# A change to a kernel

A Trainium2 kernel in Tile for eight cores. Each change is traced through the code before it is run; then its result is given, and at the end why.

## The inputs

From the reference program:

~~~python
D_MODEL = 1024
BATCH = 1
SEQ = 512
DEPTH = 2
GRID_W = 64
CTX_LEN = 256
N_BRANCH = 3
BRANCH_W = D_MODEL // 2
CONV_K = 31
DN_HEADS = 4
DN_HEAD_K = BRANCH_W // DN_HEADS
DN_HEAD_V = BRANCH_W // DN_HEADS
DN_CHUNK = 64
SHORT_K = 3
DA_HEADS = 4
DA_HEAD = BRANCH_W // (2 * DA_HEADS)
ROPE_BASE = 10000.0
Q_BLOCK = 128
RMS_EPS = 1e-6
LN_EPS = 1e-5
IN_WIDTHS = (BRANCH_W, BRANCH_W, BRANCH_W,
             BRANCH_W, BRANCH_W, BRANCH_W, BRANCH_W,
             2 * DN_HEADS, 2 * DN_HEADS,
             BRANCH_W, BRANCH_W, BRANCH_W, BRANCH_W,
             N_BRANCH * D_MODEL)
IN_SPLITS = tuple(sum(IN_WIDTHS[:i + 1]) for i in range(len(IN_WIDTHS) - 1))
N_IN = sum(IN_WIDTHS)
kernel_name = 'hybrid_conv_deltanet_diffattn_prefix_dit'
_drawn_inputs = setup_float32
def setup_float32(seed: int = 0) -> dict:
    key = jax.random.key(0)
    ks = jax.random.split(key, 24)
    f32 = jnp.float32
    nrm = lambda k, shape, s: jax.random.normal(k, shape, f32) * s
    dt = jnp.exp(jax.random.uniform(ks[11], (DEPTH, 2, DN_HEADS), f32, math.log(0.001), math.log(0.1)))
    return {
        'x': nrm(ks[0], (BATCH, SEQ, D_MODEL), 1.0),
        'c': nrm(ks[1], (BATCH, D_MODEL), 1.0),
        'ctx': nrm(ks[2], (BATCH, CTX_LEN, D_MODEL), 1.0),
        'c_ctx': nrm(ks[3], (D_MODEL,), 1.0),
        'w_ada': nrm(ks[4], (DEPTH, D_MODEL, 3 * D_MODEL), 0.5 * D_MODEL ** -0.5),
        'b_ada': nrm(ks[5], (DEPTH, 3 * D_MODEL), 0.01),
        'norm_g': 1.0 + nrm(ks[6], (DEPTH, D_MODEL), 0.02),
        'w_in': nrm(ks[7], (DEPTH, D_MODEL, N_IN), D_MODEL ** -0.5),
        'conv_w': nrm(ks[8], (DEPTH, CONV_K, BRANCH_W), CONV_K ** -0.5),
        'conv_b': nrm(ks[9], (DEPTH, BRANCH_W), 0.01),
        'conv_ln_g': 1.0 + nrm(ks[10], (DEPTH, BRANCH_W), 0.02),
        'conv_ln_b': nrm(ks[12], (DEPTH, BRANCH_W), 0.01),
        'dn_conv_w': nrm(ks[13], (DEPTH, SHORT_K, 3 * BRANCH_W), SHORT_K ** -0.5),
        'dn_a_log': jnp.log(jax.random.uniform(ks[14], (DEPTH, 2, DN_HEADS), f32, 1.0, 16.0)),
        'dn_dt_bias': dt + jnp.log(-jnp.expm1(-dt)),
        'dn_norm_g': 1.0 + nrm(ks[15], (DEPTH, DN_HEAD_V), 0.02),
        'da_q_norm_g': 1.0 + nrm(ks[16], (DEPTH, DA_HEAD), 0.02),
        'da_k_norm_g': 1.0 + nrm(ks[17], (DEPTH, DA_HEAD), 0.02),
        'da_lambda': nrm(ks[18], (DEPTH, 4, DA_HEAD), 0.1),
        'da_subln_g': 1.0 + nrm(ks[19], (DEPTH, 2 * DA_HEAD), 0.02),
        'w_branch': nrm(ks[20], (DEPTH, N_BRANCH, BRANCH_W, D_MODEL), BRANCH_W ** -0.5),
        'w_out': nrm(ks[21], (DEPTH, D_MODEL, D_MODEL), D_MODEL ** -0.5),
    }
def setup_float32(seed=0):
    import zlib
    import numpy as np
    out = dict(_drawn_inputs(seed))
    spreads = {}
    factors = {'b_ada': 5.97,
     'norm_g': 8.0,
     'conv_b': 8.0,
     'conv_ln_g': 8.0,
     'conv_ln_b': 8.0,
     'dn_norm_g': 8.0,
     'da_q_norm_g': 8.0,
     'da_k_norm_g': 8.0,
     'da_lambda': 4.456,
     'da_subln_g': 8.0}
    for name, (base, spread) in spreads.items():
        noise = np.random.default_rng([zlib.crc32(name.encode()), seed]).standard_normal(out[name].shape)
        drawn = base * np.exp(spread * noise) if base else spread * noise
        out[name] = jnp.asarray(drawn.astype(out[name].dtype))
    for name, factor in factors.items():
        out[name] = (out[name] * factor).astype(out[name].dtype)
    return out
def setup_inputs():
    return {k: jnp.asarray(v).astype(jnp.bfloat16) for k, v in setup_float32(0).items()}
~~~

## The kernel

This version passes the check below. Parts that the changes do not touch are left out, as marked.

~~~python
import math
import ml_dtypes
import numpy as np
import concourse.bass as bass
import concourse.tile as tile
from concourse import mybir
AF = mybir.ActivationFunctionType
ALU = mybir.AluOpType
F32 = mybir.dt.float32
BF = mybir.dt.bfloat16
H = mybir.dt.float16
I32 = mybir.dt.int32
LN2 = math.log(2.0)
P = 128
GROUP = [list(range(8))]
EPS = 1e-6
LN_EPS = 1e-5
BIG = -1.0e9
GS = ((0, 2, 256), (2, 4, 512))
PADOFF = (0, 258)
def input_shard_spec():
    ax = ("core_a", "core_b", "hbm")
    return {
        "x": (None, ax, None),
        "ctx": (None, ax, None),
        "w_ada": (None, None, ax),
        "b_ada": (None, ax),
    }
# ... lines 29 to 69 left out
def kernel(tc, ins, outs):
# ... lines 71 to 81 left out
    with st:
        cp = st.enter_context(tc.sbuf_pool(name="const", bufs=1))
        wp = st.enter_context(tc.sbuf_pool(name="weights", bufs=1))
        ap = st.enter_context(tc.sbuf_pool(name="acts", bufs=1))
        sp = st.enter_context(tc.sbuf_pool(name="small", bufs=2))
        pp = st.enter_context(tc.psum_pool(name="ps", bufs=2))
        def psum(name):
            return pp.tile([P, 512], F32, name=name, tag="ps")
        def psum2(name):
            return pp.tile([P, 512], F32, name=name, tag="pq")
        def psumb(name):
            return pp.tile([P, 512], F32, name=name, tag="po", bufs=2)
        def psumc(name):
            return pp.tile([P, 512], F32, name=name, tag="pc", bufs=2)
        def psum_bf(name, dt=BF):
            return pp.tile([P, 1024], dt, name=name, tag="pq")
        V, A, G = nc.vector, nc.scalar, nc.gpsimd
        xin = ap.tile([96, 1024], BF, name="xin", tag="e1")
        vr = cp.tile([38, P], BF, name="vr")
        cb = cp.tile([P, cb_np.shape[1]], BF, name="cb")
        wada0 = ap.tile([P, 8, 384], BF, name="wada0", tag="pT1")
# ... lines 103 to 116 left out
        def gated(dmas, after):
            for i in dmas:
                tc.add_manual_dep(
                    i.ins, after.ins.name,
                    mybir.DependencyInfo(mybir.DependencyClass.Sync, mybir.DependencyReason.DATA), reason="load later",
                )
        def load_win(l, names, d):
# ... lines 124 to 135 left out
            for name in names:
                ncols = sum(n for _, n in parts[name])
                t = wp.tile([P, 8, ncols], BF, name=f"w{name}{l}", tag=f"w{name}")
# ... lines 139 to 148 left out
        W = [{}, {}]
        load_win(0, ["dk"], W[0])
        dirc = cp.tile([P, 384], BF, name="dircs")
        nc.sync.dma_start(out=dirc[:], in_=dirc_d[bass.ds(sdir * 128, 128), :])
        tri, capP, capA = dirc[:, 0:128], dirc[:, 128:256], dirc[:, 256:384]
        pr1 = cp.tile([22, P], BF, name="pr1")
# ... lines 155 to 158 left out
        alog = cp.tile([P, 2, 16], BF, name="alog")
# ... lines 160 to 162 left out
        pr2 = cp.tile([100, 64], BF, name="pr2")
# ... lines 164 to 172 left out
        rope = cp.tile([P, 1024], F32, name="ropec")
        lamt = ap.tile([P, 2, 4, 64], BF, name="lamt", tag="oar")
        wada1 = [ap.tile([P, 4, 384], BF, name=f"wada1{i}", tag=("UW", "czr")[i]) for i in range(2)]
        def load_rest():
            ds_ = [nc.sync.dma_start(out=lamt[:], in_=ins["da_lambda"][:, :, :].flatten().partition_broadcast(P).rearrange("p (l a c) -> p l a c", l=2, a=4))]
            ds_ += load_win(0, ["dq", "dv", "qk"], W[0])
            ds_.append(nc.sync.dma_start(out=rope[:], in_=cs_d[:, :]))
            ds_ += load_win(0, ["av", "z", "vg", "ga"], W[0])
            for i in range(2):
                ds_.append(nc.sync.dma_start(out=wada1[i][:], in_=ins["w_ada"][1, 512 * i : 512 * i + 512].rearrange("(k p) n -> p k n", p=P)))
            return ds_
        def load_merge(l, after=None):
            d = {}
            dmas = []
            for n, nm in ((0, "wbc"), (2, "wba"), (1, "wbd")):
                t = wp.tile([P, 4, 1024], BF, name=f"{nm}{l}", tag=nm)
                dmas.append(nc.sync.dma_start(out=t[:], in_=ins["w_branch"][l, n].rearrange("(k p) n -> p k n", p=P)))
                d[nm] = t
            t = wp.tile([P, 8, 1024], BF, name=f"wo{l}", tag="wo")
# ... lines 192 to 196 left out
        warm = cp.tile([1, 1], F32, name="warm")
        V.memset(warm[:], 0.0)
        A.activation(warm[:], warm[:], AF.Exp)
        identf = cp.tile([P, P], F32, name="identf")
        V.tensor_copy(identf[:], ident)
        onesf = cp.tile([P, P], F32, name="onesf")
        G.memset(onesf[:], 1.0)
        ones = cp.tile([P, P], BF, name="ones")
        G.memset(ones[:], 1.0)
        ones_h = cp.tile([P, P], BF, name="ones_h")
        G.memset(ones_h[:], 1.0 / 128)
        ones_c = cp.tile([64, 64], BF, name="ones_c")
        G.memset(ones_c[:], 1.0 / 512)
        def rsq(dst, src, scale, eps, name, final=None):
            p, w = src.shape[0], src.shape[1]
            xv = sp.tile([p, w], F32, name=f"rx{name}", bufs=1)
            iv = sp.tile([p, w], I32, name=f"ri{name}", bufs=1)
            V.tensor_scalar(xv[:], src, scale, eps, ALU.mult, ALU.add)
            V.tensor_scalar(iv[:], xv[:].bitcast(I32), 1, None, ALU.logical_shift_right)
            V.tensor_scalar(dst.bitcast(I32), iv[:], -1, 0x5F3759DF, ALU.mult, ALU.add)
            t = iv[:].bitcast(F32)
            for it in range(2):
                V.tensor_tensor(t, dst, dst, ALU.mult)
                V.scalar_tensor_tensor(t, t, -0.5, xv[:], ALU.mult, ALU.mult)
                V.scalar_tensor_tensor(final if it == 1 and final is not None else dst, t, 1.5, dst, ALU.add, ALU.mult)
        def ln_refine(dst, w, n, name):
            e = sp.tile([P, n], F32, name=f"le{name}")
            d = sp.tile([P, n], F32, name=f"ld{name}")
            A.activation(e[:], dst, AF.Exp)
            V.tensor_tensor(d[:], w, e[:], ALU.add)
            V.reciprocal(d[:], d[:])
            V.tensor_tensor(e[:], w, e[:], ALU.subtract)
            V.tensor_tensor(e[:], e[:], d[:], ALU.mult)
            V.scalar_tensor_tensor(dst, e[:], 2.0, dst, ALU.mult, ALU.add)
        ps_v0 = psum_bf("ps_vr")
        nc.tensor.transpose(ps_v0[:, 0:38], vr[:], ident[0:38, 0:38])
        vc = cp.tile([P, 38], F32, name="vc")
# ... lines 234 to 237 left out
        cth = cp.tile([P, 2, 8], F32, name="cth")
        A.activation(cth[:], cvec, AF.Tanh, scale=0.5)
        cs = cp.tile([P, 2, 8], F32, name="cs")
        V.scalar_tensor_tensor(cs[:], cth[:], 1.0, cvec, ALU.add, ALU.mult)
        csb = cp.tile([P, 8, 4], H, name="csb")
# ... lines 243 to 246 left out
        def adaln(l, wsl):
            ps_a = psumc(f"ps_ada{l}")
            for j in range(3):
                o = j * 4
                for k in range(8):
                    nc.tensor.matmul(ps_a[:, o : o + 4], wsl(k, j), csb[:, k, :], start=k == 0, stop=k == 7)
            ada_s = cp.tile([P, 3, 2], F32, name=f"ada_s{l}")
            pav = ps_a[:, 0:12].rearrange("p (j w) -> p j w", j=3)
            V.tensor_tensor(ada_s[:], pav[:, :, 0:2], bada[:, l].unsqueeze(2).to_broadcast([P, 3, 2]), ALU.add)
            V.tensor_tensor(ada_s[:], pav[:, :, 2:4], ada_s[:], ALU.add)
            ada_r = cp.tile([P, 8, 6], F32, name=f"ada_r{l}")
            with tc.collective(replica_groups=GROUP, shared_outs=[ada_r[:]], sems=1) as cc:
                inc = cc.remote_dma_broadcast_einops(
                    ada_r[:], ada_s[:].rearrange("p j v -> p (j v)"), remote_sem=cc.sems[0], repeat="R p f -> S p R f"
                )
                cc.wait_inc(cc.sems[0], inc, acquire=[ada_r[:]])
            ada = cp.tile([P, 2, 24], F32, name=f"ada{l}")
            V.tensor_copy(
                ada[:].rearrange("p v (r j) -> p v r j", r=8), ada_r[:].rearrange("p r (j v) -> p v r j", j=3)
            )
            hA = cp.tile([P, 2, 8], F32, name=f"hA{l}")
            for v in range(2):
                V.scalar_tensor_tensor(hA[:, v, :], ada[:, v, 8:16], 1.0, normg[:, l], ALU.add, ALU.mult)
            return ada, hA
        ADA = [adaln(0, lambda k, j: wada0[:, k, j * 128 : (j + 1) * 128])]
        xres = cp.tile([96, 1024], F32, name="xres")
        G.tensor_copy(xres[:], xin[:])
        ss = cp.tile([96, 4], F32, name="ss")
        for half in range(2):
            junk = sp.tile([96, 512], BF, name="junk", bufs=1)
            A.activation(junk[:], xin[:, half * 512 : half * 512 + 512], AF.Square, accum_out=ss[:, half : half + 1])
        def params():
# ... lines 279 to 287 left out
            V.tensor_copy(cvbf[0:64, :], ps1[0:64, 98:100])
            V.tensor_copy(cvbf[64:128, :], ps1[0:64, 98:100])
            V.tensor_copy(lng[:].rearrange("p a l r -> p (a l r)"), ps1[0:64, 100:132])
            cwv = ps1[0:64, 32:94].rearrange("p (l k) -> p l k", l=2)
            for ei, eo, k0, n_, p0 in ((0, 0, 0, 16, 0), (1, 0, 1, 15, 0), (0, 1, 1, 15, 1), (1, 1, 0, 16, 0)):
                V.tensor_copy(cw[64 * ei : 64 * ei + 64, :, eo, p0 : p0 + n_], cwv[:, :, k0 : k0 + 2 * n_ - 1 : 2])
# ... lines 294 to 298 left out
        def lambdas():
            lamp = ap.tile([P, 4, 64], F32, name="lamp", tag="rb")
            lams = cp.tile([P, 4], F32, name="lams")
            lt = lamt[:].rearrange("p l (a b) c -> p (l a) b c", b=2)
            V.tensor_tensor(lamp[:], lt[:, :, 0, :], lt[:, :, 1, :], ALU.mult)
            V.tensor_reduce(lams[:], lamp[:], mybir.AxisListType.X, ALU.add)
            A.activation(lams[:], lams[:], AF.Exp)
            for l in range(2):
                V.tensor_tensor(neglam[:, l : l + 1], lams[:, 2 * l + 1 : 2 * l + 2], lams[:, 2 * l : 2 * l + 1], ALU.subtract)
                V.tensor_scalar(neglam[:, l : l + 1], neglam[:, l : l + 1], -lam_init[l], None, ALU.add)
        lam_init = [0.8 - 0.6 * math.exp(-0.3 * l) for l in range(2)]
        dnw = cp.tile([P, 18], BF, name="dnw")
        ogf = cp.tile([P, 2, 2], F32, name="ogf")
        qkgf = cp.tile([P, 2], F32, name="qkgf")
        cvbf = cp.tile([P, 2], F32, name="cvbf")
        lng = cp.tile([64, 2, 2, 8], BF, name="lng")
        cw = cp.tile([P, 2, 2, 16], BF, name="cw")
        G.memset(cw[:], 0.0)
        dtb = cp.tile([P, 2], F32, name="dtb")
        nega = cp.tile([P, 2], F32, name="nega")
        neglam = cp.tile([P, 2], F32, name="neglam")
        ident16 = cp.tile([P, P], H, name="ident16")
        rotf = cp.tile([P, P], F32, name="rotf")
        trif = cp.tile([P, P], F32, name="trif")
        def build_diag(l):
            dgs = cp.tile([P, 9, P], BF, name=f"dgs{l}", tag="dgs")
            dgc = cp.tile([P, 16, 128], BF, name=f"dgc{l}", tag="dgc")
# ... lines 326 to 339 left out
        ak = cp.tile([65, 768], H, name="ak")
        G.memset(ak[64:65, :], 64.0)
        pads = []
        for nm in ("k", "q", "v"):
            t = cp.tile([P, 772], H, name=f"pad_{nm}")
# ... lines 345 to 347 left out
        cpad = cp.tile([P, 256 + 512 + 64], H, name="cpad")
        G.memset(cpad[:], 0.0)
        Wb = W
        for l in range(2):
# ... lines 352 to 355 left out
            t0 = 32 if last else 0
            def tv(g):
                return slice(64, 96) if g == 0 else slice(0, 64)
            ada, hA = ADA[l]
            V.tensor_tensor(ss[:, 2:3], ss[:, 0:1], ss[:, 1:2], ALU.add)
            rx = sp.tile([96, 1], F32, name="rx")
            rsq(rx[:], ss[:, 2:3], 1.0 / 1024, EPS, "x")
            TN = (32, 64)
            hs = [[ap.tile([P, 4, TN[g]], H, name=f"hs{i}{g}") for g in range(2)] for i in range(2)]
            hT = [[ap.tile([P, 4, 8, TN[g]], H, name=f"hT{i}{g}") for g in range(2)] for i in range(2)]
            with tc.collective(replica_groups=GROUP, shared_outs=[t[:] for tt in hT for t in tt], sems=4) as cc:
                for i in range(2):
                    xsl = slice(512 * i, 512 * i + 512)
                    xn = ap.tile([96, 512], F32, name=f"xn{i}", tag=("t1", "t2")[i])
# ... lines 370 to 378 left out
                    for g in (1, 0):
                        v = 1 - g
                        hm = sp.tile([P, 4, TN[g]], F32, name=f"hm{g}", bufs=1)
# ... lines 382 to 398 left out
            def hmov(g, k):
                return hT[k // 4][g][:, k % 4].rearrange("p r t -> p (r t)")
            def proj(w, m0, m1, g, name, alloc=psum):
                if gate_mm[0] is not None:
                    with tc.issue_after(gate_mm[0].ins):
                        return proj_(w, m0, m1, g, name, alloc)
                return proj_(w, m0, m1, g, name, alloc)
            def proj_(w, m0, m1, g, name, alloc):
                ps = alloc(name)
                n = GS[g][2]
                for k in range(8):
                    first_mm = nc.tensor.matmul(
                        ps[0 : m1 - m0, 0:n], w[:, k, m0:m1], hmov(g, k), start=k == 0, stop=k == 7
                    )
                    mm_log.append(first_mm)
                return ps
            qkvT = {}
            cz_ps = {}
            bd = ap.tile([P, 768], F32, name="bd")
# ... lines 418 to 420 left out
            def dproj(nm, idx, g):
                if nm == "cz":
                    return proj(Wl["cz"], 0, 66, g, "ps_cz")
                return proj(Wl["d" + nm], 0, 128, g, f"ps_d{nm}")
            def dconv(nm, idx, g, ps):
                c0, nch, n = GS[g]
                if nm == "cz":
                    A.copy(bd[64:66, c0 * 128 : c0 * 128 + n], ps[64:66, 0:n])
                    if g in xg:
                        th = sp.tile([P, 512], H, name="th")
                        A.activation(th[0:64, 0:n], ps[0:64, 0:n], AF.Tanh, scale=0.5)
                        V.scalar_tensor_tensor(
                            czs[:, :, 1, tv(g)],
                            th[0:64, 0:n].rearrange("p (r t) -> p r t", r=8), 1.0,
                            ps[0:64, 0:n].rearrange("p (r t) -> p r t", r=8), ALU.add, ALU.mult,
                        )
                    return
                if nm not in qkvT:
                    qkvT[nm] = ap.tile([P, 768], H, name=f"d{nm}T")
# ... lines 440 to 448 left out
                th = sp.tile([P, 512], H, name="th")
                A.activation(th[:, 0:n], ps2[:, 0:n], AF.Tanh, scale=0.5)
                V.scalar_tensor_tensor(o[:, c0 * 128 : c0 * 128 + n], th[:, 0:n], 1.0, ps2[:, 0:n], ALU.add, ALU.mult)
            czs = ap.tile([64, 8, 2, tk], H, name=f"czs{l}", tag="czs")
            czr = ap.tile([64, 8, 2, tk], H, name=f"czr{l}", tag="czr")
# ... lines 454 to 478 left out
            sqk = ap.tile([P, 768], BF, name="sqk", tag="sqk")
            V.tensor_tensor(sqk[:], kT[:], kT[:], ALU.mult)
            sqq = ap.tile([P, 768], BF, name="sqq", tag="sqq")
# ... lines 482 to 491 left out
            zz = sp.tile([P, 2, 6], F32, name="zz")
# ... lines 493 to 495 left out
            az_ = sp.tile([P, 2, 6], F32, name="az_")
            V.scalar_tensor_tensor(az_[:], zz[:], -1.0, zz[:], ALU.mult, ALU.max)
            uu = sp.tile([P, 12], F32, name="uu")
            A.activation(uu[:], az_[:].rearrange("p a b -> p (a b)"), AF.Exp, scale=-1.0)
            wl = sp.tile([P, 24], F32, name="wl")
            yl = sp.tile([P, 24], F32, name="yl")
# ... lines 502 to 517 left out
            spl = sp.tile([P, 2, 6], F32, name="spl")
            V.scalar_tensor_tensor(spl[:], zz[:], 0.0, az_, ALU.max, ALU.add)
            gr = sp.tile([P, 3, 6], F32, name="gr")
# ... lines 521 to 523 left out
            grh = sp.tile([P, 3, 6], BF, name="grh")
            V.tensor_copy(grh[:], gr[:])
            grl = sp.tile([P, 3, 6], BF, name="grl")
# ... lines 527 to 530 left out
            cum = sp.tile([P, 2, 6], F32, name="cum")
            V.tensor_copy(cum[:], ps_cu[:, 0:12].rearrange("p (a c) -> p a c", a=2))
            colb = sp.tile([P, 6], F32, name="colb")
            V.scalar_tensor_tensor(colb[:], lr[:, 0:6], -0.5, cum[:, 0, :], ALU.mult, ALU.subtract)
            ex = sp.tile([P, 4, 6], F32, name="ex")
# ... lines 536 to 539 left out
            exs = sp.tile([P, 4, 6], F32, name="exs")
            A.activation(exs[:], ex[:], AF.Exp)
            UT = ap.tile([P, 6, P], H, name="UT", tag="UT")
            PT = ap.tile([P, 6, P], H, name="PT", tag="PT")
            qe = ap.tile([P, 768], H, name="qe", tag="qe")
            VK = ap.tile([P, 6, 256], H, name="VK", tag="xr")
            Kd = ap.tile([P, 6, P], H, name="Kd", tag="Kd")
# ... lines 547 to 559 left out
            for g in (0, 1):
# ... lines 561 to 563 left out
                dAe = ap.tile([P, 4, P], F32, name="dAe", tag="dA")
# ... lines 565 to 576 left out
                if g in xg:
                    ps_r1 = rows(g, 1, "ps_r1")
                    e1 = ap.tile([P, 512], F32, name="e1", tag="e1")
                    A.activation(e1[:, 0:n], ps_r1[:, 0:n], AF.Exp)
                    dP = ap.tile([P, 4, P], F32, name="dP")
# ... lines 582 to 585 left out
                    dPe = ap.tile([P, 4, P], F32, name="dPe", tag="dA")
# ... lines 587 to 597 left out
                for ci in range(nch):
                    cs_ = slice((c0 + ci) * 128, (c0 + ci + 1) * 128)
                    nc.tensor.transpose(ps_kt[:, ci * 128 : (ci + 1) * 128], kT[:, cs_], ident16[:])
                    nc.tensor.transpose(ps_vt[:, ci * 128 : (ci + 1) * 128], vT[:, cs_], ident16[:])
                def scale(o, ps, r):
                    V.tensor_tensor(
                        o,
                        ps[:, 0:n].rearrange("p (c i) -> p c i", c=nch),
                        exs[:, r, c0 : c0 + nch].unsqueeze(2).to_broadcast([P, nch, P]),
                        ALU.mult,
                    )
# ... lines 609 to 613 left out
            NT = [None] * 3
            for lv in range(7):
                for g in (1, 2, 0):
# ... lines 617 to 624 left out
                    if lv == 0:
                        new = sp.tile([P, 2, 2, P], H, name=f"NT{g}")
# ... lines 627 to 630 left out
                    Z = sp.tile([P, 2, P], H, name=f"Z{g}", bufs=1)
# ... lines 632 to 641 left out
                    new = sp.tile([P, 2, 2, P], H, name=f"NT{g}")
# ... lines 643 to 646 left out
            UW = ap.tile([P, 6, 256], H, name="UW", tag="UW")
            Mpos = ap.tile([P, 6, P], H, name="Mpos", tag="dkT")
            Bpos = ap.tile([P, 6, P], F32, name="Bpos", tag="e1")
            Qg = ap.tile([P, 6, P], H, name="Qg", tag="sqq")
            def pos(c):
                return sdir * (1 - 2 * c) + c if c < 2 else sdir * (7 - 2 * c) + c
            for c2 in range(3):
                ps_u = psum("ps_u")
                for e in range(2):
                    c = 2 * c2 + e
                    N_ = NT[c2][:, 0, e]
# ... lines 658 to 685 left out
            Spos = ap.tile([P, 6, P], H, name="Spos", tag="sqk")
            Snat = ap.tile([P, 6, P], H, name="Snat", tag="dvT")
            G.memset(Snat[:], 0.0)
            def chunkof(p):
                return pos(p)
# ... lines 691 to 697 left out
            ods = ap.tile([P, 8, tk], H, name=f"ods{l}", tag="qe")
            odr = ap.tile([P, 8, tk], H, name=f"odr{l}", tag="odr")
# ... lines 700 to 710 left out
            aq = ap.tile([65, 768], H, name="aq")
            av = ap.tile([P, 6, P], H, name="av")
            ps_as = psumb("ps_as")
            sqa = ap.tile([P, 768], BF, name="sqa")
            qkraw = ap.tile([P, 768], F32, name="qkraw")
# ... lines 716 to 723 left out
            ra = sp.tile([P, 12], F32, name="ra")
            rsq(ra[:], ps_as[:, 0:12], 1.0 / 64, EPS, "a")
            rah = sp.tile([P, 12], BF, name="rah")
            V.tensor_copy(rah[:], ra[:])
            ral = sp.tile([P, 12], BF, name="ral")
            V.tensor_tensor(ral[:], ra[:], rah[:], ALU.subtract)
            for g in (0, 1):
# ... lines 731 to 744 left out
                else:
                    xgn = ap.tile([P, 512], F32, name="xgn", tag="rb")
# ... lines 747 to 749 left out
                    t1 = ap.tile([P, 512], F32, name="t1")
                    G.tensor_tensor(t1[:], xgn[:], rope[:, 0:512], ALU.mult)
                    t2 = ap.tile([P, 512], F32, name="t2")
# ... lines 753 to 762 left out
            oas = ap.tile([P, 8, tk], H, name=f"oas{l}", tag="dqT")
            oar = ap.tile([P, 8, tk], H, name=f"oar{l}", tag="oar")
            for g in xg:
                c0, nch, n = GS[g]
                kgs = [0] if g == 0 else [0, 1]
                mx = sp.tile([P, 2, 4], F32, name="mx")
# ... lines 769 to 775 left out
                nm = sp.tile([P, 4], BF, name="nm")
                if g == 1:
                    mm = sp.tile([P, 4], F32, name="mm")
# ... lines 779 to 787 left out
                pT = ap.tile([P, nk, n], H, name=f"pT{g}", tag=f"pT{g}")
# ... lines 789 to 801 left out
                rs = sp.tile([P, 4], H, name="rs")
                with nc.allow_low_precision("normalizer rounded like its product"):
                    V.reciprocal(rs[:, 0:nch], ps_su[:, 0:nch])
                ps_rb = psumb("ps_rb")
                for ci in range(nch):
                    o = ps_rb[:, ci * 128 : (ci + 1) * 128]
                    nc.tensor.matmul(o, rs[:, ci : ci + 1].to_broadcast([P, P]), ident16[:], start=True, stop=True)
                rb = ap.tile([P, 512], F32, name="rb", tag="rb")
                A.copy(rb[:, 0:n], ps_rb[:, 0:n])
                V.tensor_tensor(
                    oas[:, :, tv(g)],
                    ps_av[:, 0:n].rearrange("p (r t) -> p r t", r=8),
                    rb[:, 0:n].rearrange("p (r t) -> p r t", r=8), ALU.mult,
                )
            zs = ap.tile([P, 8, tk], H, name=f"zs{l}", tag="zs")
            zr = ap.tile([P, 8, tk], H, name=f"zr{l}", tag="zr")
            for g in xg[::-1]:
                c0, nch, n = GS[g]
                ps = proj(Wl["z"], 0, 128, g, "ps_z_", psumc)
                th = sp.tile([P, 512], H, name="thc")
# ... lines 822 to 827 left out
            for g in xg[::-1]:
                c0, nch, n = GS[g]
                ps = proj(Wl["vg"], 0, 128, g, "ps_vg", psumc)
                th = sp.tile([P, 512], H, name="thc")
# ... lines 832 to 835 left out
            for g in xg[::-1]:
# ... lines 837 to 842 left out
                for e in range(2):
                    A.activation(
                        czs[:, :, 0, tv(g)][:, :, e::2], ps_cv[64 * e : 64 * e + 64, 0 : n // 2].rearrange("p (r t) -> p r t", r=8),
                        AF.Identity, bias=cvbf[64 * e : 64 * e + 64, l : l + 1],
                    )
            def a2a(pairs):
                with tc.collective(replica_groups=GROUP, shared_outs=[o[:] for o, _, _ in pairs], sems=len(pairs)) as cc:
                    for i, (o, s_, pat) in enumerate(pairs):
                        inc = cc.remote_dma_broadcast_einops(o[:], s_[:], remote_sem=cc.sems[i], rearrange=pat)
                        cc.wait_inc(cc.sems[i], inc, acquire=[o[:]])
            marks = {}
            def branch(y, w, alloc, name):
                po = ap.tile([P, 8, tk], H, name=f"{name}{l}", tag={"pc": "pc", "pa": "UT", "pd": "Kd"}[name])
                for half in range(2):
                    ps = alloc("ps_br")
                    for d4 in range(4):
                        dt_ = half * 4 + d4
                        for k in range(4):
                            marks["b" + name] = nc.tensor.matmul(
                                ps[:, d4 * tk : (d4 + 1) * tk], Wl[w][:, k, dt_ * 128 : (dt_ + 1) * 128], y[:, k, :],
                                start=k == 0, stop=k == 3,
                            )
                    A.copy(po[:, half * 4 : half * 4 + 4].rearrange("p d t -> p (d t)"), ps[:, 0 : 4 * tk])
                return po
            def headnorm(o, zog, name, alloc):
                sq = ap.tile([P, 4, tk], BF, name=f"sqh{name}{l}", tag="sqh")
                V.tensor_tensor(sq[:], o[:], o[:], ALU.mult)
                ps = alloc("ps_hn")
                for h in range(4):
                    hn_mm = nc.tensor.matmul(ps[0:tk, h : h + 1], sq[:, h, :], ones_h[:, 0:1], start=True, stop=True)
                marks[name] = hn_mm
                V.tensor_tensor(o[:], o[:], zog[:], ALU.mult)
                rf = sp.tile([tk, 4], F32, name=f"rf{tk}")
                r_ = sp.tile([tk, 4], H, name=f"rh{tk}")
                rsq(rf[:], ps[0:tk, 0:4], 1.0, EPS, f"h{tk}", final=r_[:])
                ps2 = alloc("ps_hr")
                for h in range(4):
                    nc.tensor.matmul(
                        ps2[:, h * tk : (h + 1) * tk], r_[:, h : h + 1].to_broadcast([tk, P]), ident16[0:tk, 0:tk], start=True, stop=True
                    )
                y = ap.tile([P, 4, tk], H, name=f"{name}{l}", tag=name)
                V.tensor_tensor(y[:], o[:], ps2[:, 0 : 4 * tk].rearrange("p (h t) -> p h t", h=4), ALU.mult)
                return y
            if l == 0:
                ADA.append(adaln(1, lambda k, j: wada1[k // 4][:, k % 4, j * 128 : (j + 1) * 128]))
# ... lines 888 to 890 left out
            for zi in range(2):
                t = ap.tile([P, 4, tk], H, name=f"zog{zi}{l}", tag=f"zog{zi}")
# ... lines 893 to 895 left out
            ps_mu = psumc("ps_mu")
            for r in range(8):
                nc.tensor.matmul(ps_mu[0:64, 0:tk], ones_c[:], czr[:, r, 0, :], start=r == 0, stop=r == 7)
            xc = ap.tile([64, 8, tk], H, name=f"xc{l}", tag="mb")
            V.tensor_tensor(xc[:], czr[:, :, 0, :], ps_mu[0:64, 0:tk].unsqueeze(1).to_broadcast([64, 8, tk]), ALU.subtract)
            sqc = ap.tile([64, 8, tk], BF, name=f"sqc{l}", tag="sqa")
            A.activation(sqc[:], xc[:], AF.Square)
            ps_var = psumc("ps_var")
            for r in range(8):
                nc.tensor.matmul(ps_var[0:64, 0:tk], ones_c[:], sqc[:, r, :], start=r == 0, stop=r == 7)
            rv = sp.tile([64, 96], F32, name="rv", bufs=1)
            rsq(rv[:, 0:tk], ps_var[0:64, 0:tk], 1.0, LN_EPS, f"v{tk}")
            cy = ap.tile([64, 8, tk], F32, name=f"cy{l}", tag="bd")
            V.tensor_tensor(cy[:], xc[:], rv[:, 0:tk].unsqueeze(1).to_broadcast([64, 8, tk]), ALU.mult)
            V.tensor_tensor(cy[:], cy[:], lng[:, 0, l, :].unsqueeze(2).to_broadcast([64, 8, tk]), ALU.mult)
            V.tensor_tensor(cy[:], cy[:], lng[:, 1, l, :].unsqueeze(2).to_broadcast([64, 8, tk]), ALU.add)
            ct = ap.tile([64, 8, tk], H, name=f"ct{l}", tag="mb")
            A.activation(ct[:], cy[:], AF.Tanh, scale=0.5)
            V.scalar_tensor_tensor(cy[:], ct[:], 1.0, cy[:], ALU.add, ALU.mult)
            yc = ap.tile([P, 4, tk], H, name=f"yc{l}", tag="yc")
            for e in range(2):
                V.scalar_tensor_tensor(
                    yc[64 * e : 64 * e + 64], cy[:].rearrange("p (h s) t -> p h s t", s=2)[:, :, e, :], 0.25,
                    czr[:].rearrange("p (h s) a t -> p h s a t", s=2)[:, :, e, 1, :], ALU.mult, ALU.mult,
                )
# ... lines 921 to 923 left out
            od = ap.tile([P, 4, tk], F32, name=f"od{l}", tag="dP")
# ... lines 925 to 927 left out
            a2a(((oar, oas, "R p S t -> S p R t"),))
            oav = oar[:].rearrange("p (h s) t -> p h s t", s=2)
            oa = ap.tile([P, 4, tk], F32, name=f"oa{l}", tag="dA")
# ... lines 931 to 933 left out
            gl = ap.tile([P, 8, 96], H, name=f"gl{l}", tag="gl")
            A.activation(gl[:, :, 0:64], ada[:, 0, 16:24].unsqueeze(2).to_broadcast([P, 8, 64]), AF.Copy, scale=0.5)
            A.activation(gl[:, :, 64:96], ada[:, 1, 16:24].unsqueeze(2).to_broadcast([P, 8, 32]), AF.Copy, scale=0.5)
            gatT = ap.tile([96, 1024], F32, name=f"gatT{l}", tag="gatT")
# ... lines 938 to 943 left out
            def gates(js):
                pairs = []
                for j in js:
                    gate_mm[0] = (ods_mm, marks["bpd"], marks["yd"])[j]
                    gs = ap.tile([P, 8, tk], H, name=f"gs{j}{l}", tag=(f"gs{j}", "PT", "gs2")[j])
                    gr[j] = ap.tile([P, 8, tk], H, name=f"gr{j}{l}", tag=f"gr{j}")
                    for g in xg[::-1]:
                        n = GS[g][2]
                        ps = proj(Wl["ga"], 128 * j, 128 * j + 128, g, "ps_ga", psum2)
                        A.activation(gs[:, :, tv(g)], ps[:, 0:n].rearrange("p (r t) -> p r t", r=8), AF.Tanh, scale=0.5)
                    pairs.append((gr[j], gs, "R p S t -> S p R t"))
                a2a(pairs)
            gates((0, 2))
            m = ap.tile([P, 8, tk], H, name=f"m{l}", tag="qkraw")
            V.scalar_tensor_tensor(m[:], gr[0][:], 1.0, pc[:], ALU.add, ALU.mult)
            V.scalar_tensor_tensor(pa[:], gr[2][:], 1.0, pa[:], ALU.add, ALU.mult)
            V.tensor_tensor(m[:], m[:], pa[:], ALU.add)
            gates((1,))
            mb = ap.tile([P, 8, tk], H, name=f"mb{l}", tag="mb")
            for half in range(2):
                hh = slice(4 * half, 4 * half + 4)
                V.scalar_tensor_tensor(pd[:, hh], gr[1][:, hh], 1.0, pd[:, hh], ALU.add, ALU.mult)
                V.tensor_tensor(mb[:, hh], m[:, hh], pd[:, hh], ALU.add)
# ... lines 967 to 972 left out
            if last:
                xo = ap.tile([64, 1024], BF, name="xo", tag="rb")
            for half in range(2):
                cols = slice(half * 512, half * 512 + 512)
                tmp = ap.tile([96, 512], F32, name=f"tmp{l}{half}", tag=("t1", "t2")[half])
# ... lines 978 to 980 left out
                else:
                    V.tensor_tensor(xres[:, cols], xres[:, cols], tmp[:], ALU.add)
                    junk = sp.tile([96, 512], BF, name="junk", bufs=1)
                    A.activation(junk[:], xres[:, cols], AF.Square, accum_out=ss[:, half : half + 1])
        xall = wp.tile([64, 8, 1024], BF, name="xall", tag="wo")
# ... lines 986 to 990 left out
~~~

## The check

Each version is built for the chip and then run in the instruction-level simulator with its race detector on. The run must end, and the outputs must be finite and agree with the reference within bounds. A version can fail by a data race, a semaphore race, a deadlock, NaN or inf, wrong values, a read of memory that it has not written, or a refusal by the build. The simulator fills memory that was never written with NaN and refuses most reads of bytes that still belong to an earlier tile. Tile gives a tile its slot at its first write; tiles of one tag take their slots in the order in which the code first writes them, while other ready work may be reordered; a deadlock over slots is found when the kernel is built.

## Change 1, to the kernel above

~~~diff
--- before.py
+++ after.py
@@ -16,6 +16,7 @@
 EPS = 1e-6
 LN_EPS = 1e-5
 BIG = -1.0e9
+RS_C2, RS_B, RS_A, RS_MAGIC = 6.6327553250286115, -3.2899232491135417, 4.86530448411514, float(0x5F360000)
 GS = ((0, 2, 256), (2, 4, 512))
 PADOFF = (0, 258)
 def input_shard_spec():
@@ -205,20 +206,20 @@
         G.memset(ones[:], 1.0)
         ones_h = cp.tile([P, P], BF, name="ones_h")
         G.memset(ones_h[:], 1.0 / 128)
-        ones_c = cp.tile([64, 64], BF, name="ones_c")
-        G.memset(ones_c[:], 1.0 / 512)
+        ones_c = cp.tile([P, P], BF, name="ones_c")
+        G.memset(ones_c[:], 0.0)
+        for e in range(2):
+            G.memset(ones_c[64 * e : 64 * e + 64, 64 * e : 64 * e + 64], 1.0 / 512)
         def rsq(dst, src, scale, eps, name, final=None):
             p, w = src.shape[0], src.shape[1]
             xv = sp.tile([p, w], F32, name=f"rx{name}", bufs=1)
-            iv = sp.tile([p, w], I32, name=f"ri{name}", bufs=1)
-            V.tensor_scalar(xv[:], src, scale, eps, ALU.mult, ALU.add)
-            V.tensor_scalar(iv[:], xv[:].bitcast(I32), 1, None, ALU.logical_shift_right)
-            V.tensor_scalar(dst.bitcast(I32), iv[:], -1, 0x5F3759DF, ALU.mult, ALU.add)
-            t = iv[:].bitcast(F32)
-            for it in range(2):
-                V.tensor_tensor(t, dst, dst, ALU.mult)
-                V.scalar_tensor_tensor(t, t, -0.5, xv[:], ALU.mult, ALU.mult)
-                V.scalar_tensor_tensor(final if it == 1 and final is not None else dst, t, 1.5, dst, ALU.add, ALU.mult)
+            t = sp.tile([p, w], F32, name=f"ri{name}", bufs=1)
+            V.tensor_scalar(xv[:], src, scale * RS_C2, eps * RS_C2, ALU.mult, ALU.add)
+            V.tensor_scalar(dst.bitcast(I32), xv[:].bitcast(I32), -0.5, RS_MAGIC, ALU.mult, ALU.add)
+            V.tensor_tensor(t[:], dst, dst, ALU.mult)
+            V.tensor_tensor(t[:], t[:], xv[:], ALU.mult)
+            V.scalar_tensor_tensor(t[:], t[:], RS_B, t[:], ALU.add, ALU.mult)
+            V.scalar_tensor_tensor(final if final is not None else dst, t[:], RS_A, dst, ALU.add, ALU.mult)
         def ln_refine(dst, w, n, name):
             e = sp.tile([P, n], F32, name=f"le{name}")
             d = sp.tile([P, n], F32, name=f"ld{name}")
@@ -254,6 +255,8 @@
             pav = ps_a[:, 0:12].rearrange("p (j w) -> p j w", j=3)
             V.tensor_tensor(ada_s[:], pav[:, :, 0:2], bada[:, l].unsqueeze(2).to_broadcast([P, 3, 2]), ALU.add)
             V.tensor_tensor(ada_s[:], pav[:, :, 2:4], ada_s[:], ALU.add)
+            return ada_s
+        def adaln_x(l, ada_s):
             ada_r = cp.tile([P, 8, 6], F32, name=f"ada_r{l}")
             with tc.collective(replica_groups=GROUP, shared_outs=[ada_r[:]], sems=1) as cc:
                 inc = cc.remote_dma_broadcast_einops(
@@ -268,7 +271,7 @@
             for v in range(2):
                 V.scalar_tensor_tensor(hA[:, v, :], ada[:, v, 8:16], 1.0, normg[:, l], ALU.add, ALU.mult)
             return ada, hA
-        ADA = [adaln(0, lambda k, j: wada0[:, k, j * 128 : (j + 1) * 128])]
+        ADA = [adaln_x(0, adaln(0, lambda k, j: wada0[:, k, j * 128 : (j + 1) * 128]))]
         xres = cp.tile([96, 1024], F32, name="xres")
         G.tensor_copy(xres[:], xin[:])
         ss = cp.tile([96, 4], F32, name="ss")
@@ -287,7 +290,8 @@
             V.tensor_copy(qkgf[64:128, :], ps1[0:64, 96:98])
             V.tensor_copy(cvbf[0:64, :], ps1[0:64, 98:100])
             V.tensor_copy(cvbf[64:128, :], ps1[0:64, 98:100])
-            V.tensor_copy(lng[:].rearrange("p a l r -> p (a l r)"), ps1[0:64, 100:132])
+            for e in range(2):
+                V.tensor_copy(lng[64 * e : 64 * e + 64].rearrange("p a l r -> p (a l r)"), ps1[0:64, 100:132])
             cwv = ps1[0:64, 32:94].rearrange("p (l k) -> p l k", l=2)
             for ei, eo, k0, n_, p0 in ((0, 0, 0, 16, 0), (1, 0, 1, 15, 0), (0, 1, 1, 15, 1), (1, 1, 0, 16, 0)):
                 V.tensor_copy(cw[64 * ei : 64 * ei + 64, :, eo, p0 : p0 + n_], cwv[:, :, k0 : k0 + 2 * n_ - 1 : 2])
@@ -311,7 +315,7 @@
         ogf = cp.tile([P, 2, 2], F32, name="ogf")
         qkgf = cp.tile([P, 2], F32, name="qkgf")
         cvbf = cp.tile([P, 2], F32, name="cvbf")
-        lng = cp.tile([64, 2, 2, 8], BF, name="lng")
+        lng = cp.tile([P, 2, 2, 8], BF, name="lng")
         cw = cp.tile([P, 2, 2, 16], BF, name="cw")
         G.memset(cw[:], 0.0)
         dtb = cp.tile([P, 2], F32, name="dtb")
@@ -356,6 +360,8 @@
             t0 = 32 if last else 0
             def tv(g):
                 return slice(64, 96) if g == 0 else slice(0, 64)
+            def tvh(g):
+                return slice(32, 48) if g == 0 else slice(0, 32)
             ada, hA = ADA[l]
             V.tensor_tensor(ss[:, 2:3], ss[:, 0:1], ss[:, 1:2], ALU.add)
             rx = sp.tile([96, 1], F32, name="rx")
@@ -429,11 +435,12 @@
                     if g in xg:
                         th = sp.tile([P, 512], H, name="th")
                         A.activation(th[0:64, 0:n], ps[0:64, 0:n], AF.Tanh, scale=0.5)
-                        V.scalar_tensor_tensor(
-                            czs[:, :, 1, tv(g)],
-                            th[0:64, 0:n].rearrange("p (r t) -> p r t", r=8), 1.0,
-                            ps[0:64, 0:n].rearrange("p (r t) -> p r t", r=8), ALU.add, ALU.mult,
-                        )
+                        for e in range(2):
+                            V.scalar_tensor_tensor(
+                                czs[64 * e : 64 * e + 64, :, 1, tvh(g)],
+                                th[0:64, e:n:2].rearrange("p (r t) -> p r t", r=8), 1.0,
+                                ps[0:64, e:n:2].rearrange("p (r t) -> p r t", r=8), ALU.add, ALU.mult,
+                            )
                     return
                 if nm not in qkvT:
                     qkvT[nm] = ap.tile([P, 768], H, name=f"d{nm}T")
@@ -449,8 +456,8 @@
                 th = sp.tile([P, 512], H, name="th")
                 A.activation(th[:, 0:n], ps2[:, 0:n], AF.Tanh, scale=0.5)
                 V.scalar_tensor_tensor(o[:, c0 * 128 : c0 * 128 + n], th[:, 0:n], 1.0, ps2[:, 0:n], ALU.add, ALU.mult)
-            czs = ap.tile([64, 8, 2, tk], H, name=f"czs{l}", tag="czs")
-            czr = ap.tile([64, 8, 2, tk], H, name=f"czr{l}", tag="czr")
+            czs = ap.tile([P, 8, 2, tk // 2], H, name=f"czs{l}", tag="czs")
+            czr = ap.tile([P, 8, 2, tk // 2], H, name=f"czr{l}", tag="czr")
             pend = []
             for u in units:
                 if u[0] == "v" and u[2] == 1:
@@ -799,20 +806,23 @@
                         nc.tensor.matmul(
                             ps_su[:, ci : ci + 1], pT[:, kt, ci * 128 : (ci + 1) * 128], ones[:, 0:1], start=kt == 0, stop=kt == nk - 1
                         )
-                rs = sp.tile([P, 4], H, name="rs")
-                with nc.allow_low_precision("normalizer rounded like its product"):
-                    V.reciprocal(rs[:, 0:nch], ps_su[:, 0:nch])
-                ps_rb = psumb("ps_rb")
-                for ci in range(nch):
-                    o = ps_rb[:, ci * 128 : (ci + 1) * 128]
-                    nc.tensor.matmul(o, rs[:, ci : ci + 1].to_broadcast([P, P]), ident16[:], start=True, stop=True)
-                rb = ap.tile([P, 512], F32, name="rb", tag="rb")
-                A.copy(rb[:, 0:n], ps_rb[:, 0:n])
-                V.tensor_tensor(
-                    oas[:, :, tv(g)],
-                    ps_av[:, 0:n].rearrange("p (r t) -> p r t", r=8),
-                    rb[:, 0:n].rearrange("p (r t) -> p r t", r=8), ALU.mult,
-                )
+                def att_fin(g=g, c0=c0, nch=nch, n=n, ps_su=ps_su, ps_av=ps_av):
+                    rs = sp.tile([P, 4], H, name="rs")
+                    with nc.allow_low_precision("normalizer rounded like its product"):
+                        V.reciprocal(rs[:, 0:nch], ps_su[:, 0:nch])
+                    ps_rb = psumb("ps_rb")
+                    for ci in range(nch):
+                        o = ps_rb[:, ci * 128 : (ci + 1) * 128]
+                        nc.tensor.matmul(o, rs[:, ci : ci + 1].to_broadcast([P, P]), ident16[:], start=True, stop=True)
+                    rb = ap.tile([P, 512], F32, name="rb", tag="rb")
+                    A.copy(rb[:, 0:n], ps_rb[:, 0:n])
+                    V.tensor_tensor(
+                        oas[:, :, tv(g)],
+                        ps_av[:, 0:n].rearrange("p (r t) -> p r t", r=8),
+                        rb[:, 0:n].rearrange("p (r t) -> p r t", r=8), ALU.mult,
+                    )
+                if g == 0:
+                    att_fin()
             zs = ap.tile([P, 8, tk], H, name=f"zs{l}", tag="zs")
             zr = ap.tile([P, 8, tk], H, name=f"zr{l}", tag="zr")
             for g in xg[::-1]:
@@ -840,11 +850,10 @@
                 for t in range(16):
                     s0 = off - 15 + 2 * t
                     nc.tensor.matmul(ps_cv[:, 0 : n // 2], dgc[:, t, :], cpad[:, s0 : s0 + n : 2], start=t == 0, stop=t == 15)
-                for e in range(2):
-                    A.activation(
-                        czs[:, :, 0, tv(g)][:, :, e::2], ps_cv[64 * e : 64 * e + 64, 0 : n // 2].rearrange("p (r t) -> p r t", r=8),
-                        AF.Identity, bias=cvbf[64 * e : 64 * e + 64, l : l + 1],
-                    )
+                A.activation(
+                    czs[:, :, 0, tvh(g)], ps_cv[:, 0 : n // 2].rearrange("p (r t) -> p r t", r=8),
+                    AF.Identity, bias=cvbf[:, l : l + 1],
+                )
             def a2a(pairs):
                 with tc.collective(replica_groups=GROUP, shared_outs=[o[:] for o, _, _ in pairs], sems=len(pairs)) as cc:
                     for i, (o, s_, pat) in enumerate(pairs):
@@ -866,7 +875,7 @@
                 return po
             def headnorm(o, zog, name, alloc):
                 sq = ap.tile([P, 4, tk], BF, name=f"sqh{name}{l}", tag="sqh")
-                V.tensor_tensor(sq[:], o[:], o[:], ALU.mult)
+                marks["sq" + name] = V.tensor_tensor(sq[:], o[:], o[:], ALU.mult)
                 ps = alloc("ps_hn")
                 for h in range(4):
                     hn_mm = nc.tensor.matmul(ps[0:tk, h : h + 1], sq[:, h, :], ones_h[:, 0:1], start=True, stop=True)
@@ -884,7 +893,7 @@
                 V.tensor_tensor(y[:], o[:], ps2[:, 0 : 4 * tk].rearrange("p (h t) -> p h t", h=4), ALU.mult)
                 return y
             if l == 0:
-                ADA.append(adaln(1, lambda k, j: wada1[k // 4][:, k % 4, j * 128 : (j + 1) * 128]))
+                ada_s1 = adaln(1, lambda k, j: wada1[k // 4][:, k % 4, j * 128 : (j + 1) * 128])
             a2a(((zr, zs, "R p S t -> S p R t"),))
             zrv = zr[:].rearrange("p (h s) t -> p h s t", s=2)
             zog = []
@@ -893,41 +902,48 @@
                 V.tensor_scalar(t[:], zrv[:, :, zi, :], ogf[:, zi, l : l + 1], None, ALU.mult)
                 zog.append(t)
             a2a(((czr, czs, "R p S a t -> S p R a t"),))
+            th_ = tk // 2
             ps_mu = psumc("ps_mu")
             for r in range(8):
-                nc.tensor.matmul(ps_mu[0:64, 0:tk], ones_c[:], czr[:, r, 0, :], start=r == 0, stop=r == 7)
-            xc = ap.tile([64, 8, tk], H, name=f"xc{l}", tag="mb")
-            V.tensor_tensor(xc[:], czr[:, :, 0, :], ps_mu[0:64, 0:tk].unsqueeze(1).to_broadcast([64, 8, tk]), ALU.subtract)
-            sqc = ap.tile([64, 8, tk], BF, name=f"sqc{l}", tag="sqa")
+                nc.tensor.matmul(ps_mu[:, 0:th_], ones_c[:], czr[:, r, 0, :], start=r == 0, stop=r == 7)
+            xc = ap.tile([P, 8, th_], H, name=f"xc{l}", tag="mb")
+            V.tensor_tensor(xc[:], czr[:, :, 0, :], ps_mu[:, 0:th_].unsqueeze(1).to_broadcast([P, 8, th_]), ALU.subtract)
+            sqc = ap.tile([P, 8, th_], BF, name=f"sqc{l}", tag="sqa")
             A.activation(sqc[:], xc[:], AF.Square)
             ps_var = psumc("ps_var")
             for r in range(8):
-                nc.tensor.matmul(ps_var[0:64, 0:tk], ones_c[:], sqc[:, r, :], start=r == 0, stop=r == 7)
-            rv = sp.tile([64, 96], F32, name="rv", bufs=1)
-            rsq(rv[:, 0:tk], ps_var[0:64, 0:tk], 1.0, LN_EPS, f"v{tk}")
-            cy = ap.tile([64, 8, tk], F32, name=f"cy{l}", tag="bd")
-            V.tensor_tensor(cy[:], xc[:], rv[:, 0:tk].unsqueeze(1).to_broadcast([64, 8, tk]), ALU.mult)
-            V.tensor_tensor(cy[:], cy[:], lng[:, 0, l, :].unsqueeze(2).to_broadcast([64, 8, tk]), ALU.mult)
-            V.tensor_tensor(cy[:], cy[:], lng[:, 1, l, :].unsqueeze(2).to_broadcast([64, 8, tk]), ALU.add)
-            ct = ap.tile([64, 8, tk], H, name=f"ct{l}", tag="mb")
+                nc.tensor.matmul(ps_var[:, 0:th_], ones_c[:], sqc[:, r, :], start=r == 0, stop=r == 7)
+            rv = sp.tile([P, 48], F32, name="rv", bufs=1)
+            rsq(rv[:, 0:th_], ps_var[:, 0:th_], 1.0, LN_EPS, f"v{tk}")
+            cy = ap.tile([P, 8, th_], F32, name=f"cy{l}", tag="bd")
+            V.tensor_tensor(cy[:], xc[:], rv[:, 0:th_].unsqueeze(1).to_broadcast([P, 8, th_]), ALU.mult)
+            V.tensor_tensor(cy[:], cy[:], lng[:, 0, l, :].unsqueeze(2).to_broadcast([P, 8, th_]), ALU.mult)
+            V.tensor_tensor(cy[:], cy[:], lng[:, 1, l, :].unsqueeze(2).to_broadcast([P, 8, th_]), ALU.add)
+            ct = ap.tile([P, 8, th_], H, name=f"ct{l}", tag="mb")
             A.activation(ct[:], cy[:], AF.Tanh, scale=0.5)
             V.scalar_tensor_tensor(cy[:], ct[:], 1.0, cy[:], ALU.add, ALU.mult)
             yc = ap.tile([P, 4, tk], H, name=f"yc{l}", tag="yc")
-            for e in range(2):
-                V.scalar_tensor_tensor(
-                    yc[64 * e : 64 * e + 64], cy[:].rearrange("p (h s) t -> p h s t", s=2)[:, :, e, :], 0.25,
-                    czr[:].rearrange("p (h s) a t -> p h s a t", s=2)[:, :, e, 1, :], ALU.mult, ALU.mult,
-                )
+            for par in range(2):
+                for e in range(2):
+                    p0 = slice(64 * par, 64 * par + 64)
+                    V.scalar_tensor_tensor(
+                        yc[64 * e : 64 * e + 64, :, par::2], cy[p0].rearrange("p (h s) t -> p h s t", s=2)[:, :, e, :], 0.25,
+                        czr[p0].rearrange("p (h s) a t -> p h s a t", s=2)[:, :, e, 1, :], ALU.mult, ALU.mult,
+                    )
             pc = branch(yc, "wbc", psumc, "pc")
             a2a(((odr, ods, "R p S t -> S p R t"),))
             odv = odr[:].rearrange("p (h s) t -> p h s t", s=2)
-            od = ap.tile([P, 4, tk], F32, name=f"od{l}", tag="dP")
+            od = ap.tile([P, 4, tk], H, name=f"od{l}", tag="dP")
             V.tensor_tensor(od[:], odv[:, :, 0, :], odv[:, :, 1, :], ALU.add)
             yd = headnorm(od, zog[0], "yd", psum)
             pd = branch(yd, "wbd", psum, "pd")
+            if l == 0:
+                ADA.append(adaln_x(1, ada_s1))
+            with tc.issue_after(marks["sqyd"].ins):
+                att_fin()
             a2a(((oar, oas, "R p S t -> S p R t"),))
             oav = oar[:].rearrange("p (h s) t -> p h s t", s=2)
-            oa = ap.tile([P, 4, tk], F32, name=f"oa{l}", tag="dA")
+            oa = ap.tile([P, 4, tk], H, name=f"oa{l}", tag="dA")
             V.scalar_tensor_tensor(oa[:], oav[:, :, 1, :], neglam[:, l : l + 1], oav[:, :, 0, :], ALU.mult, ALU.add)
             ya = headnorm(oa, zog[1], "ya", psumb)
             pa = branch(ya, "wba", psumb, "pa")
@@ -944,7 +960,7 @@
             def gates(js):
                 pairs = []
                 for j in js:
-                    gate_mm[0] = (ods_mm, marks["bpd"], marks["yd"])[j]
+                    gate_mm[0] = (ods_mm, marks["yd"], marks["bpd"])[j]
                     gs = ap.tile([P, 8, tk], H, name=f"gs{j}{l}", tag=(f"gs{j}", "PT", "gs2")[j])
                     gr[j] = ap.tile([P, 8, tk], H, name=f"gr{j}{l}", tag=f"gr{j}")
                     for g in xg[::-1]:
@@ -953,17 +969,18 @@
                         A.activation(gs[:, :, tv(g)], ps[:, 0:n].rearrange("p (r t) -> p r t", r=8), AF.Tanh, scale=0.5)
                     pairs.append((gr[j], gs, "R p S t -> S p R t"))
                 a2a(pairs)
-            gates((0, 2))
+            gates((0,))
             m = ap.tile([P, 8, tk], H, name=f"m{l}", tag="qkraw")
             V.scalar_tensor_tensor(m[:], gr[0][:], 1.0, pc[:], ALU.add, ALU.mult)
-            V.scalar_tensor_tensor(pa[:], gr[2][:], 1.0, pa[:], ALU.add, ALU.mult)
-            V.tensor_tensor(m[:], m[:], pa[:], ALU.add)
             gates((1,))
+            V.scalar_tensor_tensor(pd[:], gr[1][:], 1.0, pd[:], ALU.add, ALU.mult)
+            V.tensor_tensor(m[:], m[:], pd[:], ALU.add)
+            gates((2,))
             mb = ap.tile([P, 8, tk], H, name=f"mb{l}", tag="mb")
             for half in range(2):
                 hh = slice(4 * half, 4 * half + 4)
-                V.scalar_tensor_tensor(pd[:, hh], gr[1][:, hh], 1.0, pd[:, hh], ALU.add, ALU.mult)
-                V.tensor_tensor(mb[:, hh], m[:, hh], pd[:, hh], ALU.add)
+                V.scalar_tensor_tensor(pa[:, hh], gr[2][:, hh], 1.0, pa[:, hh], ALU.add, ALU.mult)
+                V.tensor_tensor(mb[:, hh], m[:, hh], pa[:, hh], ALU.add)
             ps_w = [psum("ps_wo"), psum("ps_wo")]
             for k in range(8):
                 for half in range(2):
~~~

### Trace

1. The hunks in order.
 - New constants `RS_C2, RS_B, RS_A, RS_MAGIC`.
 - `ones_c` grows from [64,64] to a [128,128] block diagonal. `rsq` becomes one cubic step, and its `ri` tile becomes F32.
 - `adaln` is split into a matmul part and `adaln_x`, which holds the collective. `ADA[0]` calls both.
 - `lng` has 128 partitions and is filled twice. `tvh` is new.
 - `czs`/`czr` become [128,8,2,tk//2], parity on partition halves, with the same tags. The cz gate write, the conv activation, the layer-norm tiles `xc`, `sqc`, `rv`, `cy`, `ct` and the `yc` write follow.
 - The attention tail becomes `att_fin`: at once for g=0, otherwise after `marks["sqyd"]`.
 - `adaln_x(1, …)` moves behind `pd`; `od` and `oa` become fp16.
 - The gates run as 0, 1, 2, with `marks["yd"]` and `marks["bpd"]` exchanged.

2. `rsq` arithmetic. The seed approximates 1/sqrt(x') with x' = 6.63276·x. With z = y0²·x', the result is y0·(z² + B·z + A). At z = 1 this gives 1 − 3.28992 + 4.86530 = 2.57538, and sqrt(6.63276) = 2.57541, so the scale cancels. The slope of sqrt(z)·(A+Bz+z²) at 1 is 2.43265 − 4.93488 + 2.5 = −0.0022, nearly flat. The second derivative is −1.2163 − 2.4674 + 3.75 = 0.066, also small. The seed misses by a few percent, so z misses by about 0.07, and the cubic term leaves about 1e-4 or less. That is far below bf16 rounding.

3. Does the seed instruction survive fp32 arithmetic? The Trainium skill's VectorE page says integer operands are converted and are exact only below 2^24. Bits near 1.07e9 lose about seven low bits. An error of 64 against 2^23 moves the seed by about 1e-5, and the next step shrinks it. For x' = 1: 1597374464 − 0.5·1065353216 = 1064697856, which fits int32 and is a float slightly below 1. Eps is scaled by `RS_C2` too, so the sum stays positive. `xv`, `dst` and `t` are each written before they are read. `final` replaces only the last destination, and `dst` was already written by the seed.

4. `ones_c`. It is zeroed over 128 partitions, then blocks [0:64,0:64] and [64:128,64:128] receive 1/512. Each Q7 core rewrites its own partitions, and all three memsets are on GpSimd. For an output partition in 64..127 the sum runs over input partitions 64..127 only. Eight accumulations over r give 8·64 = 512 channels: the mean.

5. The cz gate. For g=1, n=512: `e:n:2` has 256 columns, (r=8, t=32), and `tvh(1)` is 0:32. For g=0, n=256: 128 columns, t=16, and `tvh(0)` is 32:48. Each r block has 64 or 32 tokens, an even number, so flat parity is token parity. The inputs are `th` in SBUF and `ps` in PSUM, so only one tensor comes from PSUM, and the two SBUF input hang needs two SBUF tensors. The output at partition 64 spans exactly 64 partitions. With tk=96 the half width is 48 and both ranges fill it. With tk=64 only g=1 runs, and 0:32 fills 32.

6. Conv. `ps_cv` rows 64e hold parity e, as the removed lines read them. The single activation writes 128 partitions × 8 × 32 (g=1) or 16 (g=0). The bias `cvbf[:, l:l+1]` was copied into both halves. Both planes a=0 and a=1 of `czs` are therefore written before the exchange. The pattern "R p S a t -> S p R a t" matches the new four-axis tiles, with one letter for the cores.

7. Layer norm. `ps_mu[:, 0:th_]` is 48 or 32 fp32 columns in one bank. `rv` is [P,48] and is sliced to `th_`. `lng` needs partitions 64:128, and the loop over e writes both halves. The tiles halve in free size under unchanged tags, so space does not grow there. `ones_c` and `lng` add a few hundred bytes at most.

8. The `yc` write. par=0,e=0: `yc[0:64,:,0::2]` takes `cy[0:64]`, r=2h. par=0,e=1: `yc[64:128,:,0::2]` takes the same partitions, r=2h+1. par=1 reads 64:128 into odd columns. Half index 32 is token 64 for par=0, index 47 with par=1 is token 95. Both SBUF inputs start at 64·par, in the same quadrant. The four writes tile `yc` fully, each [64,4,th_].

9. `adaln(1)` stays where it was, so `wada1[1]` (tag "czr") is still read in the code before `czr0` is written. `ada_s1` lives in the const pool under its own name, so delaying its exchange reuses nothing. `ADA[1]` is appended before l=1 starts. Every core runs the same collective order: zr, czr, odr, ada1, oar, gates.

10. Does deferring `att_fin` close a cycle? Its vector instructions wait for the `sqyd` square, which needs `od`, `odr` and `ods`. None of these reads `oas`. The exchange of `oar` comes in the code after `att_fin`. `rb` (tag "rb") lies between `xgn` and `xo` in code order, and no printed tile of that tag was crossed. `rs` and `ps_rb` are allocated inside the function. The defaults bind g, c0, nch, n, `ps_su` and `ps_av` of that trip.

11. The PSUM cost: `ps_su` and `ps_av` stay live across z, vg, conv, ada1, mu, var and the `yc` branch, which mostly use tag "pc" with two buffers. If both were in "pc", `ps_z_` would want a slot that is held until `sqyd`. `zs` and later exchanges would then stand behind it, a possible cycle. If both are in "po", the next printed "po" tile is `ps_rb`, which takes `ps_su`'s slot after the reciprocal, as in the old order. The allocating lines 789 to 801 are left out, as are 837 to 842 for `ps_cv`. This stays open, without a printed fault.

12. Which `att_fin` runs late? It is the one from the last trip. `xg` is set in left-out lines. If its order is (0,1) or (1,), g=0 finishes in the loop and g=1 is the last binding. Uses of `xg[::-1]` to put g=1 first elsewhere fit that order. Both column ranges of `oas` are then written, 64:96 and 0:64.

13. fp16 `od` and `oa`. The inputs `odr` and `oar` are already fp16. `o*zog` is a product of moderate values, with `ogf` about 4 or less, and should stay well below 65504. The extra rounding is about 5e-4 relative. `sq` remains bf16, and the sums go through PSUM in fp32. Both inputs of each op start at partition 0.

14. Gates. `marks["yd"]` and `marks["bpd"]` exist before `gates((1,))` and `gates((2,))`. `m` = gate0·pc, then gate1·pd is added, then gate2·pa in halves into `mb`: the same three terms. `gr[2]` is written by its exchange before the half loop. `mb` shares its tag with `ct`, whose last reader is the `cy` update, earlier.

15. Weighing. The riskiest new access is the late read of `ps_su`/`ps_av`; "po" as their tag, with `ps_rb` next, would close it. The parity relayout is closed by the four `yc` writes with `par::2`. A slot deadlock is the leading residual fault, then wrong values from `rsq`, which the constants in step 2 argue against. The forecast is a pass.

Verdict before the run: it passes the check (chance of passing: 82 in 100).

### Result

The version passed the check.

## Why change 1 passed

A near version produced NaN or inf:

~~~text
concourse.bass_interp.WorkerFailure: Worker process crashed during simulation: 1 (exit code 1), 2 (exit code 1), 3 (exit code 1), 4 (exit code 1), 5 (exit code 1), 6 (exit code 1), 7 (exit code 1), 8 (exit code 1)
Worker 1 raised bass_rust.NonfiniteError: pT0_1225 has 30 nonfinite elements, 0.091552734375%
(The other workers' errors are in this exception's `raised`, and on stderr.)
~~~

From that version to this one:

~~~diff
--- before.py
+++ after.py
@@ -17,5 +17,5 @@
 LN_EPS = 1e-5
 BIG = -1.0e9
-RS_C2, RS_B, RS_A, RS_MAGIC = 0.1507669062096281, -3.2899232491135417, 4.86530448411514, float(0x5F360000)
+RS_C2, RS_B, RS_A, RS_MAGIC = 6.6327553250286115, -3.2899232491135417, 4.86530448411514, float(0x5F360000)
 GS = ((0, 2, 256), (2, 4, 512))
 PADOFF = (0, 258)
~~~

The riskiest place is the constant in `V.tensor_scalar(xv[:], src, scale * RS_C2, eps * RS_C2, ALU.mult, ALU.add)`. The polynomial does not end at 1: at z = 1, `RS_A` + `RS_B` + 1 = 2.57538. The result is therefore 2.57538/sqrt(RS_C2·x), and only `RS_C2` = 6.63276, whose root is 2.57541, gives 1/sqrt(x). The deciding rule is this arithmetic in the code.

The near version held the reciprocal, 0.150767. Its root is 0.38829, so every `rsq` came out 6.633 times too large. The call `rsq(ra[:], ps_as[:, 0:12], 1.0 / 64, EPS, "a")` feeds the attention query and key norms. If both sides carry the factor, the logits grow about 44 times. The message names `pT0_1225`, the fp16 tile `pT = ap.tile([P, nk, n], H, ...)` of g = 0. fp16 ends at 65504, so an exponent above about 11.1 overflows. The likely route is that the bf16 shift `nm` rounds a much larger maximum. The lines that apply `ra` and `nm` are left out.

The seed also holds: 1597374464 − 532676608 = 1064697856 for x' = 1, and the fp32 rounding of the bits costs about 1e-5, which the cubic step shrinks. The simulator run does not show the chip's result: not run.

The trace in hindsight. The forecast was right. Step 2 decided it: both 2.57538 and 2.57541 recount correctly, as do slope −0.0022 and curvature 0.066.

Step 4 is false in "Each Q7 core rewrites its own partitions": cores are counted from the operand's start, so the memset at partition 64 uses cores 0 to 3, while the full memset wrote partitions 64 to 127 with cores 4 to 7. Their order needs a wait. No race was reported; the chip was not run.

Step 11 rested on left-out allocations and step 12 on the unseen `xg`; the pass settles that no slot deadlock arose and the outputs agree. Step 13's "moderate values" was a guess, settled for these inputs only.

To carry over. When a reciprocal square root is replaced by a scaled seed and polynomial, evaluate the polynomial at z = 1 and check that it equals the square root of the input scale, not of its reciprocal.
